# A change to a kernel

A Trainium2 kernel in Tile. Each change is traced through the code before it is run; then its result is given, and at the end why.

## The inputs

From the reference program:

~~~python
D_MODEL = 1024
BATCH = 1
SEQ = 256
DEPTH = 2
HEAD_DIM = 64
MOBA_HEADS = 4
DIFF_HEADS = 4
DSA_HEADS = 4
DIFF_V_DIM = 2 * HEAD_DIM
IDX_HEADS = 8
IDX_DIM = 64
MOBA_BLOCK = 256
MOBA_TOPK = 3
DSA_TOPK_MAX = 256
ROPE_THETA = 10000.0
EPS = 1e-6
Q_BLOCK = 128
MOBA_Q_CHUNK = 32
D_FF = -(-8 * D_MODEL // (3 * 256)) * 256
MOBA_W = MOBA_HEADS * HEAD_DIM
DIFF_QK_W = DIFF_HEADS * 2 * HEAD_DIM
DIFF_V_W = DIFF_HEADS * DIFF_V_DIM
DSA_W = DSA_HEADS * HEAD_DIM
IDX_Q_W = IDX_HEADS * IDX_DIM
MIX_W = MOBA_W + DIFF_V_W + DSA_W
IN_COLS = 3 * MOBA_W + 2 * DIFF_QK_W + DIFF_V_W + 3 * DSA_W + IDX_Q_W + IDX_DIM + IDX_HEADS
kernel_name = "hybrid_moba_diff_dsa_block"
_drawn_inputs = setup_inputs
def setup_inputs(seed: int = 0) -> dict:
    key = jax.random.key(seed)
    ks = jax.random.split(key, 12)
    f32 = jnp.float32
    def nrm(k, shape, scale):
        return jax.random.normal(k, shape, f32) * scale
    return {
        "x": nrm(ks[0], (BATCH, SEQ, D_MODEL), 1.0),
        "attn_norm_g": 1.0 + nrm(ks[1], (DEPTH, D_MODEL), 0.05),
        "w_in": nrm(ks[2], (DEPTH, D_MODEL, IN_COLS), D_MODEL ** -0.5),
        "q_norm_g": 1.0 + nrm(ks[3], (DEPTH, 3, HEAD_DIM), 0.05),
        "k_norm_g": 1.0 + nrm(ks[4], (DEPTH, 3, HEAD_DIM), 0.05),
        "diff_lambda": nrm(ks[5], (DEPTH, 4, HEAD_DIM), 0.1),
        "diff_subln_g": 1.0 + nrm(ks[6], (DEPTH, DIFF_V_DIM), 0.05),
        "w_out": nrm(ks[7], (DEPTH, MIX_W, D_MODEL), MIX_W ** -0.5),
        "ffn_norm_g": 1.0 + nrm(ks[8], (DEPTH, D_MODEL), 0.05),
        "w_gate": nrm(ks[9], (DEPTH, D_MODEL, D_FF), D_MODEL ** -0.5),
        "w_up": nrm(ks[10], (DEPTH, D_MODEL, D_FF), D_MODEL ** -0.5),
        "w_down": nrm(ks[11], (DEPTH, D_FF, D_MODEL), D_FF ** -0.5),
    }
def setup_inputs(seed=0):
    import zlib
    import numpy as np
    out = dict(_drawn_inputs(seed))
    spreads = {}
    factors = {}
    for name, (base, spread) in spreads.items():
        noise = np.random.default_rng([zlib.crc32(name.encode()), seed]).standard_normal(out[name].shape)
        drawn = base * np.exp(spread * noise) if base else spread * noise
        out[name] = __import__('jax').numpy.asarray(drawn.astype(out[name].dtype))
    for name, factor in factors.items():
        out[name] = (out[name] * factor).astype(out[name].dtype)
    return out
~~~

## The kernel

This version passes the check below. Lines that stand in the diff are not repeated here, as marked.

~~~python
import math
from contextlib import ExitStack
import concourse.bass as bass
import concourse.tile as tile
from concourse import mybir
from concourse.masks import make_identity
from concourse._compat import with_exitstack
F32 = mybir.dt.float32
F32R = mybir.dt.float32r
AF = mybir.ActivationFunctionType
OP = mybir.AluOpType
AX = mybir.AxisListType
P = 128
D = 1024
KT = D // P
S = 256
NT = S // P
HD = 64
DFF = 2816
FC = 256
NFC = DFF // FC
EPS = 1e-6
NEG = -1.0e30
NEG_IDX = -3.0e38
TOPK = S // 4
# ... lines 26 to 38 stand in the diff
    tc: tile.TileContext,
    x_in: bass.AP,
    attn_norm_g: bass.AP,
    w_in: bass.AP,
    q_norm_g: bass.AP,
    k_norm_g: bass.AP,
    diff_lambda: bass.AP,
    diff_subln_g: bass.AP,
    w_out: bass.AP,
    ffn_norm_g: bass.AP,
    w_gate: bass.AP,
    w_up: bass.AP,
    w_down: bass.AP,
    rope: bass.AP,
    causal: bass.AP,
    out: bass.AP,
):
    nc = tc.nc
    depth = w_in.shape[0]
    x_in = x_in[0]
    out = out[0]
    const = ctx.enter_context(tc.tile_pool(name="const", bufs=1))
    wraw = ctx.enter_context(tc.tile_pool(name="wraw", bufs=3))
    wsplit = ctx.enter_context(tc.tile_pool(name="wsplit", bufs=4))
    act = ctx.enter_context(tc.tile_pool(name="act", bufs=1))
    qk = ctx.enter_context(tc.tile_pool(name="qk", bufs=1))
    tmp = ctx.enter_context(tc.tile_pool(name="tmp", bufs=2))
    ps_acc = ctx.enter_context(tc.tile_pool(name="ps_acc", bufs=4, space=bass.MemoryType.PSUM))
    ps_wk = ctx.enter_context(tc.tile_pool(name="ps_wk", bufs=4, space=bass.MemoryType.PSUM))
    uid = [0]
    def nm(s):
        uid[0] += 1
        return f"{s}_{uid[0]}"
    def acc_bank():
        return ps_acc.tile([P, 512], F32, tag="acc", name=nm("acc"))
    def wk_bank():
        return ps_wk.tile([P, 512], F32, tag="wk", name=nm("wk"))
    xt = [act.tile([P, D], F32, tag=f"x{t}", name=f"x{t}") for t in range(NT)]
    for t in range(NT):
        nc.sync.dma_start(xt[t], x_in[t * P : (t + 1) * P, :])
    ident = const.tile([P, P], F32, tag="ident", name="ident")
    make_identity(nc, ident)
    grows = const.tile([2 * depth * KT + depth, P], F32, tag="grows", name="grows")
    nc.scalar.dma_start(grows[0 : depth * KT, :], attn_norm_g.rearrange("l (k p) -> (l k) p", p=P))
    nc.scalar.dma_start(
        grows[depth * KT : 2 * depth * KT, :], ffn_norm_g.rearrange("l (k p) -> (l k) p", p=P)
    )
    nc.scalar.dma_start(grows[2 * depth * KT :, :], diff_subln_g)
    ropes = const.tile([P, NT, 2, HD], F32, tag="ropes", name="ropes")
    nc.scalar.dma_start(ropes, rope.rearrange("(t p) s d -> p t s d", p=P))
    gqk = const.tile([P, 2, depth * 3 * HD], F32, tag="gqk", name="gqk")
    nc.scalar.dma_start(gqk[:, 0, :], q_norm_g.rearrange("l j d -> (l j d)").partition_broadcast(P))
    nc.scalar.dma_start(gqk[:, 1, :], k_norm_g.rearrange("l j d -> (l j d)").partition_broadcast(P))
    pens = const.tile([P, 2, S], F32, tag="pens", name="pens")
    nc.scalar.dma_start(pens, causal.rearrange("s p k -> p s k"))
    lamb = const.tile([P, depth, 4, HD], F32, tag="lamb", name="lamb")
    nc.scalar.dma_start(
        lamb.rearrange("p l f d -> p (l f d)"),
        diff_lambda.rearrange("l f d -> (l f d)").partition_broadcast(P),
    )
    nhalf = const.tile([P, 8], F32, tag="nhalf", name="nhalf")
    nc.gpsimd.memset(nhalf, -0.5)
    gcol = const.tile([P, 2 * depth * KT + depth], F32, tag="gcol", name="gcol")
    ngr = 2 * depth * KT + depth
    pg = wk_bank()
    nc.tensor.transpose(pg[:, :ngr], grows, ident[:ngr, :ngr])
    nc.vector.tensor_copy(gcol, pg[:, :ngr])
    nlam = const.tile([P, depth], F32, tag="nlam", name="nlam")
    lsum = const.tile([P, 2 * depth], F32, tag="lsum", name="lsum")
    lexp = const.tile([P, 2 * depth], F32, tag="lexp", name="lexp")
    ljunk = const.tile([P, HD], F32, tag="ljunk", name="ljunk")
    for l in range(depth):
        for e in range(2):
            nc.vector.tensor_tensor_reduce(
                ljunk, lamb[:, l, 2 * e, :], lamb[:, l, 2 * e + 1, :], scale=1.0, scalar=0.0,
                op0=OP.mult, op1=OP.add, accum_out=lsum[:, 2 * l + e : 2 * l + e + 1],
            )
    nc.scalar.activation(lexp, lsum, AF.Exp)
    for l in range(depth):
        lam_init = 0.8 - 0.6 * math.exp(-0.3 * l)
        nc.vector.scalar_tensor_tensor(
            nlam[:, l : l + 1], lexp[:, 2 * l + 1 : 2 * l + 2], -lam_init, lexp[:, 2 * l : 2 * l + 1],
            op0=OP.add, op1=OP.subtract,
        )
        c = 2 * depth * KT + l
        nc.vector.tensor_scalar_mul(gcol[:, c : c + 1], gcol[:, c : c + 1], 1.0 - lam_init)
# ... lines 125 to 133 stand in the diff
        n = len(kts) * w
        raw = wraw.tile([P, 2048], F32, tag="raw", name=nm("raw"))
        nc.sync.dma_start(
# ... lines 137 to 147 stand in the diff
            nc.sync.dma_start(
                rv[:, :, s, :],
                w[l, kts[0] * P : (kts[-1] + 1) * P, fc * FC : (fc + 1) * FC].rearrange(
# ... lines 151 to 159 stand in the diff
        nc.tensor.matmul(o, aH[:, kt, tok], wH[:, k, cols], start=start, stop=False)
        nc.tensor.matmul(o, aH[:, kt, tok], wL[:, k, cols], start=False, stop=False)
        nc.tensor.matmul(o, aL[:, kt, tok], wH[:, k, cols], start=False, stop=stop)
    def rsqrt_mean(dst, ssum, n, inv):
        nc.gpsimd.tensor_scalar(dst, ssum, inv, EPS, op0=OP.mult, op1=OP.add)
        nc.gpsimd.tensor_tensor(dst, dst, nhalf[:, :n], op=OP.pow)
    def norm_transpose(g0, hT, t):
        hH, hL = hT
        tok = slice(t * P, (t + 1) * P)
        for half in range(2):
            b = wk_bank().rearrange("p (k q) -> p k q", q=P)
            for j in range(4):
                kt = 4 * half + j
                nc.tensor.transpose(b[:, j, :], xt[t][:, kt * P : (kt + 1) * P], ident)
            xg = tmp.tile([P, 4, P], F32, tag="w2", bufs=4, name=nm("xg"))
            nc.vector.tensor_mul(
                xg, b, gcol[:, g0 + 4 * half : g0 + 4 * half + 4].unsqueeze(2).to_broadcast([P, 4, P])
            )
            ks = slice(4 * half, 4 * half + 4)
            nc.scalar.activation(hH[:, ks, tok], xg, AF.Copy)
            nc.vector.tensor_sub(hL[:, ks, tok], xg, hH[:, ks, tok].bitcast(F32))
        junk = tmp.tile([P, D], F32, tag="junk", name=nm("junk"), bufs=1)
        ss = tmp.tile([P, 1], F32, tag="ss", name=nm("ss"), bufs=4)
        nc.scalar.activation(junk, xt[t], AF.Square, accum_out=ss)
# ... lines 184 to 189 stand in the diff
        gl = gqk[:, :, l * 3 * HD : (l + 1) * 3 * HD].rearrange("p s (j d) -> p s j d", d=HD)
        for t in range(NT):
            for s in range(2):
# ... lines 193 to 227 stand in the diff
                dst, b, rx[t], cv.unsqueeze(1).to_broadcast([P, nh, HD]), op0=OP.mult, op1=OP.mult
            )
            for a, o in ((0, 32), (32, 0)):
                nc.vector.scalar_tensor_tensor(
                    bb[:, :nh, a : a + 32], b[:, :, o : o + 32], rx[t],
                    sv[:, a : a + 32].unsqueeze(1).to_broadcast([P, nh, 32]),
# ... lines 234 to 274 stand in the diff
            nc.vector.tensor_tensor_reduce(
# ... lines 276 to 514 stand in the diff
                nc.vector.scalar_tensor_tensor(
                    ff, b[:, FC : 2 * FC], r2[t], sg, op0=OP.mult, op1=OP.mult
                )
# ... lines 518 to 528 stand in the diff
                cs = slice(512 * hf, 512 * hf + 512)
                nc.vector.tensor_add(xt[t][:, cs], xt[t][:, cs], dacc[t][hf])
                if l == depth - 1:
                    nc.sync.dma_start(out[t * P : (t + 1) * P, cs], xt[t][:, cs])
_INS = [
    "x", "attn_norm_g", "w_in", "q_norm_g", "k_norm_g", "diff_lambda", "diff_subln_g",
    "w_out", "ffn_norm_g", "w_gate", "w_up", "w_down",
]
_OUTS = [((1, 256, 1024), "float32")]
def _tables():
    import numpy as np
    inv = (1.0 / np.power(10000.0, np.arange(0, HD, 2, dtype=np.float64) / HD)).astype(np.float32)
    ang = (np.arange(S, dtype=np.float32)[:, None] * inv[None, :]).astype(np.float64)
    c, s = np.cos(ang), np.sin(ang)
    rope = np.stack(
        [np.concatenate([c, c], 1), np.concatenate([-s, s], 1)], axis=1
    ).astype(np.float32)
    blk = np.tril(np.ones((P, P), bool))
    keep = np.concatenate([np.ones((P, P), bool), blk], axis=1)
    causal = np.stack(
        [np.where(keep, 0.0, NEG), np.where(keep, 0.0, NEG_IDX)]
    ).astype(np.float32)
    return {"rope": rope, "causal": causal}
def kernel(**inputs):
    import numpy as _np
    import concourse.bacc as _bacc
    import concourse.tile as _tile
    from concourse import mybir as _mybir
    from concourse.bass_utils import run_bass_kernel_spmd as _run
    nc = _bacc.Bacc("TRN2", target_bir_lowering=False, num_devices=1)
    arrays, args = {}, []
    named = {n: _np.ascontiguousarray(inputs[n]) for n in _INS}
    named.update(_tables())
    for name, a in named.items():
        arrays[f"in_{name}_dram"] = a
        args.append(
            nc.dram_tensor(f"in_{name}_dram", a.shape, _mybir.dt.from_np(a.dtype), kind="ExternalInput").ap()
        )
    for i, (shape, dtype) in enumerate(_OUTS):
        dt = _mybir.dt.from_np(_np.dtype(dtype))
        args.append(nc.dram_tensor(f"out_{i}_dram", shape, dt, kind="ExternalOutput").ap())
    with _tile.TileContext(nc) as tc:
        hybrid_block(tc, *args)
    r = _run(nc, [arrays], core_ids=[0])
    return r.results[0]["out_0_dram"]
~~~

## The check

Each version is built for the chip and then run in the instruction-level simulator with its race detector on. The run must end, and the outputs must be finite and agree with the reference within bounds. A version can fail by a data race, a semaphore race, a deadlock, NaN or inf, wrong values, a read of memory that it has not written, or a refusal by the build. The simulator fills memory that was never written with NaN and refuses most reads of bytes that still belong to an earlier tile. Tile gives a tile its slot at its first write; tiles of one tag take their slots in the order in which the code first writes them, while other ready work may be reordered; a deadlock over slots is found when the kernel is built.

## Change 1, to the kernel above

~~~diff
--- before.py
+++ after.py
@@ -26,13 +26,15 @@
 CHUNKS = {
     "idx": (3200, 3656),
     "sv_iq": (2816, 3200),
-    "sqk": (2304, 2816),
     "dq": (768, 1280),
     "dk": (1280, 1792),
+    "sqk": (2304, 2816),
+    "mqk": (0, 512),
     "dv": (1792, 2304),
-    "mqk": (0, 512),
     "mv": (512, 768),
 }
+OUT_ORDER = [(6, 7), (2, 3), (4, 5), (0, 1)]
+AHEAD = 3
 @with_exitstack
 def hybrid_block(
     ctx: ExitStack,
@@ -125,9 +127,8 @@
     def split(raw, n):
         h = wsplit.tile([P, 2048], F32R, tag="wh", name=nm("wh"))
         lo = wsplit.tile([P, 2048], F32R, tag="wl", name=nm("wl"))
-        with tc.high_priority():
-            nc.scalar.activation(h[:, :n], raw[:, :n], AF.Copy)
-            nc.vector.tensor_sub(lo[:, :n], raw[:, :n], h[:, :n].bitcast(F32))
+        nc.scalar.activation(h[:, :n], raw[:, :n], AF.Copy)
+        nc.vector.tensor_sub(lo[:, :n], raw[:, :n], h[:, :n].bitcast(F32))
         return h, lo
     def load_cols(src, kts, c0, c1):
         w = c1 - c0
@@ -137,11 +138,9 @@
             raw[:, :n].rearrange("p (k c) -> p k c", c=w),
             src[kts[0] * P : (kts[-1] + 1) * P, c0:c1].rearrange("(k p) c -> p k c", p=P),
         )
-        h, lo = split(raw, n)
-        v = lambda t: t[:, :n].rearrange("p (k c) -> p k c", c=w)
-        return v(h), v(lo)
+        return tuple(v[:, :n].rearrange("p (k c) -> p k c", c=w) for v in split(raw, n))
     def load_gu(l, fc, kts):
-        n = len(kts) * 512
+        n = len(kts) * 2 * FC
         raw = wraw.tile([P, 2048], F32, tag="raw", name=nm("raw"))
         rv = raw[:, :n].rearrange("p (k s c) -> p k s c", s=2, c=FC)
         for s, w in enumerate((w_gate, w_up)):
@@ -151,9 +150,44 @@
                     "(k p) c -> p k c", p=P
                 ),
             )
-        h, lo = split(raw, n)
-        v = lambda t: t[:, :n].rearrange("p (k c) -> p k c", c=512)
-        return v(h), v(lo)
+        return tuple(v[:, :n].rearrange("p (k c) -> p k c", c=2 * FC) for v in split(raw, n))
+    lo4, hi4 = [0, 1, 2, 3], [4, 5, 6, 7]
+    plan = []
+    for l in range(depth):
+        for name, (c0, c1) in CHUNKS.items():
+            for kts in ([lo4, hi4] if c1 - c0 > 256 else [lo4 + hi4]):
+                plan.append(((l, name, kts[0]), load_cols, (w_in[l], kts, c0, c1)))
+        for kts in OUT_ORDER:
+            plan.append(((l, "out", kts[0]), load_cols, (w_out[l], kts, 0, D)))
+        for fc in range(NFC + 1):
+            if fc < NFC:
+                for kts in (lo4, hi4):
+                    plan.append(((l, "gu", fc, kts[0]), load_gu, (l, fc, kts)))
+            if fc > 0:
+                plan.append(
+                    ((l, "down", fc - 1), load_cols, (w_down[l], [2 * fc - 2, 2 * fc - 1], 0, D))
+                )
+    where = {key: n for n, (key, _, _) in enumerate(plan)}
+    loaded = {}
+    issued = [0]
+    def weight(*key):
+        n = where[key]
+        while issued[0] < min(len(plan), n + 1 + AHEAD):
+            k, fn, args = plan[issued[0]]
+            loaded[k] = fn(*args)
+            issued[0] += 1
+        return loaded.pop(key)
+    side = []
+    def pump(n):
+        while n > 0 and side:
+            try:
+                next(side[0])
+                n -= 1
+            except StopIteration:
+                side.pop(0)
+    def drain():
+        while side:
+            pump(1)
     def mm3(o, aT, kt, tok, w, k, cols, start, stop):
         aH, aL = aT
         wH, wL = w
@@ -184,6 +218,16 @@
         r = tmp.tile([P, 1], F32, tag="rx", name=nm("rx"), bufs=4)
         rsqrt_mean(r, ss, 1, 1.0 / D)
         return r
+    def heads(ap):
+        return ap.rearrange("p (h d) -> p h d", d=HD)
+    def kspan(t):
+        return P * (t + 1)
+    def toks(t):
+        return slice(t * P, (t + 1) * P)
+    def causal_pen(t):
+        return pens[:, 0, S - kspan(t) :]
+    def bcast(ap, n):
+        return ap.unsqueeze(2).to_broadcast([P, ap.shape[1], n])
     for l in range(depth):
         rc = qk.tile([P, NT, 6, HD], F32, tag="rc", name=nm("rc"))
         rs = qk.tile([P, NT, 6, HD], F32, tag="rs", name=nm("rs"))
@@ -193,35 +237,35 @@
                 js = slice(3 * s, 3 * s + 3)
                 cc = ropes[:, t, 0, :].unsqueeze(1).to_broadcast([P, 3, HD])
                 nc.gpsimd.tensor_tensor(rc[:, t, js, :], gl[:, s], cc, op=OP.mult)
-                for e in range(2):
-                    a, b = (0, 32) if e == 0 else (32, 0)
+                for a, b in ((0, 32), (32, 0)):
                     sn = ropes[:, t, 1, a : a + 32].unsqueeze(1).to_broadcast([P, 3, 32])
                     nc.gpsimd.tensor_tensor(
                         rs[:, t, js, a : a + 32], gl[:, s, :, b : b + 32], sn, op=OP.mult
                     )
-        hH = act.tile([P, KT, S], F32R, tag="hH", name=nm("hH"))
-        hL = act.tile([P, KT, S], F32R, tag="hL", name=nm("hL"))
-        hT = (hH, hL)
-        mH = act.tile([P, KT, S], F32R, tag="mH", name=nm("mH"))
-        mL = act.tile([P, KT, S], F32R, tag="mL", name=nm("mL"))
+        hT = tuple(act.tile([P, KT, S], F32R, tag=f"h{e}", name=nm("h")) for e in "HL")
+        mT = tuple(act.tile([P, KT, S], F32R, tag=f"m{e}", name=nm("m")) for e in "HL")
+        mH, mL = mT
         rx = [norm_transpose(l * KT, hT, t) for t in range(NT)]
-        def project(name):
+        def project(name, post, pumps, t_outer=False):
             c0, c1 = CHUNKS[name]
             w = c1 - c0
-            if w <= 256:
-                units = [(load_cols(w_in[l], list(range(8)), c0, c1), range(8))]
-            else:
-                units = [
-                    (load_cols(w_in[l], [0, 1, 2, 3], c0, c1), range(0, 4)),
-                    (load_cols(w_in[l], [4, 5, 6, 7], c0, c1), range(4, 8)),
-                ]
-            for t in range(NT):
-                b = acc_bank()
-                tok = slice(t * P, (t + 1) * P)
-                for wt, kts in units:
-                    for k, kt in enumerate(kts):
-                        mm3(b[:, :w], hT, kt, tok, wt, k, slice(0, w), kt == 0, kt == KT - 1)
-                yield t, b
+            nk = 4 if w > 256 else 8
+            banks = [acc_bank() for _ in range(NT)]
+            units = {}
+            steps = [(u, t) for u in range(0, KT, nk) for t in range(NT)]
+            if t_outer:
+                steps.sort(key=lambda v: v[1])
+            for u, t in steps:
+                if u not in units:
+                    units[u] = weight(l, name, u)
+                for k in range(nk):
+                    mm3(
+                        banks[t][:, :w], hT, u + k, toks(t), units[u], k, slice(0, w),
+                        u + k == 0, u + k == KT - 1,
+                    )
+                if u + nk == KT:
+                    post(t, banks[t])
+                pump(pumps)
         def rope_apply(b, nh, t, cv, sv, dst):
             bb = tmp.tile([P, 8, HD], F32, tag="w2", bufs=4, name=nm("ropeb"))
             nc.vector.scalar_tensor_tensor(
@@ -234,41 +278,25 @@
                     op0=OP.mult, op1=OP.mult,
                 )
             nc.vector.tensor_add(dst, dst, bb[:, :nh, :])
-        def head_rstd(b, nh, t):
+        def head_rstd(b, n, t, dst):
             sq = tmp.tile([P, 8, HD], F32, tag="w2", bufs=4, name=nm("sq"))
-            nc.scalar.activation(sq[:, :nh, :], b, AF.Square, scale=rx[t])
+            nc.scalar.activation(sq[:, :n, :], b, AF.Square, scale=rx[t])
             ss = tmp.tile([P, 8], F32, tag="ssh", name=nm("ssh"), bufs=4)
-            nc.vector.tensor_reduce(ss[:, :nh], sq[:, :nh, :], axis=AX.X, op=OP.add)
-            return ss
-        def transpose_pairs(src, npair, dstT, t):
+            nc.vector.tensor_reduce(ss[:, :n], sq[:, :n, :], axis=AX.X, op=OP.add)
+            rsqrt_mean(dst, ss[:, :n], n, 1.0 / HD)
+        def transpose_pairs(src, dstTs, t):
             b = wk_bank().rearrange("p (k q) -> p k q", q=P)
-            for j in range(npair):
+            n = src.shape[1] // 2
+            for j in range(n):
                 nc.tensor.transpose(b[:, j, :], src[:, 2 * j : 2 * j + 2, :], ident)
-            nc.scalar.activation(dstT[:, :, t * P : (t + 1) * P], b[:, :npair, :], AF.Copy)
-        def do_q(b, nh, t, j, dstT, key):
-            ss = head_rstd(b, nh, t)
-            rq = qk.tile([P, 8], F32, tag=f"rq_{key}{t}", name=nm("rq"))
-            rsqrt_mean(rq[:, :nh], ss[:, :nh], nh, 1.0 / HD)
-            nc.gpsimd.tensor_scalar_mul(rq[:, :nh], rq[:, :nh], -(HD ** -0.5))
-            q = tmp.tile([P, 8, HD], F32, tag="qr", name=nm("qr"))
-            rope_apply(b, nh, t, rc[:, t, j], rs[:, t, j], q[:, :nh, :])
-            transpose_pairs(q, nh // 2, dstT, t)
-            return rq
-        def do_k(b, nh, t, j, dstT):
-            ss = head_rstd(b, nh, t)
-            rk = tmp.tile([P, 8], F32, tag="rk", name=nm("rk"), bufs=4)
-            rsqrt_mean(rk[:, :nh], ss[:, :nh], nh, 1.0 / HD)
-            k = tmp.tile([P, 8, HD], F32, tag="qr", name=nm("kr"))
-            rope_apply(b, nh, t, rc[:, t, 3 + j], rs[:, t, 3 + j], k[:, :nh, :])
-            nc.vector.tensor_mul(
-                k[:, :nh, :], k[:, :nh, :], rk[:, :nh].unsqueeze(2).to_broadcast([P, nh, HD])
-            )
-            transpose_pairs(k, nh // 2, dstT, t)
-        def heads(ap):
-            return ap.rearrange("p (h d) -> p h d", d=HD)
-        def kspan(t):
-            return P * (t + 1)
-        def softmax_exp(sc, t, pen, nrq, key):
+            at = 0
+            for dst in dstTs:
+                m = dst.shape[1]
+                nc.scalar.activation(dst[:, :, toks(t)], b[:, at : at + m, :], AF.Copy)
+                at += m
+        def neg_scale(rq, n):
+            nc.gpsimd.tensor_scalar_mul(rq[:, :n], rq[:, :n], -(HD ** -0.5))
+        def softmax_exp(sc, t, pen, nrq, se):
             n = kspan(t)
             sm = tmp.tile([P, S], F32, tag="sm", name=nm("sm"))
             mn = tmp.tile([P, 1], F32, tag="mn", name=nm("mn"), bufs=8)
@@ -276,239 +304,265 @@
                 sm[:, :n], sc, pen, scale=nrq, scalar=3.0e38, op0=OP.add, op1=OP.min, accum_out=mn
             )
             p = tmp.tile([P, S], F32, tag="p", name=nm("p"), bufs=4)
-            se = tmp.tile([P, 1], F32, tag="se", name=nm("se"), bufs=8)
             nc.scalar.activation(p[:, :n], sm[:, :n], AF.Exp, bias=mn, scale=-1.0, accum_out=se)
-            ri = tmp.tile([P, 1], F32, tag="ri", name=nm("ri"), bufs=8)
-            nc.vector.reciprocal(ri, se)
-            return p, ri
-        def score(qT, kT, pair, e, t, b, off):
+            return p
+        def score(qT, kT, pair, e, t, b):
             n = kspan(t)
             rows = slice(HD * e, HD * e + HD)
+            o = b[:, t * P : t * P + n]
             nc.tensor.matmul(
-                b[:, off : off + n], qT[rows, pair, t * P : (t + 1) * P], kT[rows, pair, :n],
-                start=True, stop=True,
+                o, qT[rows, pair, toks(t)], kT[rows, pair, :n], start=True, stop=True
             )
-            return b[:, off : off + n]
-        def probs_T(ps, key, bufs):
+            return o
+        def probs_T(ps, tag):
             b = wk_bank()
             nc.tensor.transpose(b[:, 0:P], ps[0][:, 0:P], ident)
             nc.tensor.transpose(b[:, P : 2 * P], ps[1][:, 0:P], ident)
             nc.tensor.transpose(b[:, 2 * P : 3 * P], ps[1][:, P : 2 * P], ident)
-            pT = tmp.tile([P, 3 * P], F32, tag=f"pT", name=nm("pT"), bufs=4)
+            pT = tmp.tile([P, 3 * P], F32, tag=tag, name=nm("pT"), bufs=4)
             nc.scalar.activation(pT, b[:, : 3 * P], AF.Copy)
             return pT
-        def plain_head(qT, kT, h, rqs, pen_of):
-            pair, e = h // 2, h % 2
-            ps = []
-            b = wk_bank()
+        def pv(o, pT, v, cols, t):
+            nc.tensor.matmul(o, pT[:, toks(t)], v[0][:, cols], start=True, stop=t == 0)
+            if t == 1:
+                nc.tensor.matmul(o, pT[:, 2 * P : 3 * P], v[1][:, cols], start=False, stop=True)
+        def plain_heads(qT, kT, rqs, pen_of, key):
+            se = [qk.tile([P, 4], F32, tag=f"se{t}", name=nm("se"), bufs=2) for t in range(NT)]
+            pTs = []
+            for h in range(4):
+                b = wk_bank()
+                ps = []
+                for t in range(NT):
+                    sc = score(qT, kT, h // 2, h % 2, t, b)
+                    ps.append(
+                        softmax_exp(sc, t, pen_of(t), rqs[t][:, h : h + 1], se[t][:, h : h + 1])
+                    )
+                yield
+                pTs.append(probs_T(ps, "pT"))
+                yield
             for t in range(NT):
-                sc = score(qT, kT, pair, e, t, b, t * P)
-                p, ri = softmax_exp(sc, t, pen_of(t), rqs[t][:, h : h + 1], "p")
-                nc.vector.tensor_scalar_mul(p[:, : kspan(t)], p[:, : kspan(t)], ri)
-                ps.append(p)
-            return probs_T(ps, "p", 4)
-        def plain_pv(pTs, v, pair, kt):
-            b = wk_bank()
-            for e in range(2):
-                rows = slice(HD * e, HD * e + HD)
-                cols = slice((2 * pair + e) * HD, (2 * pair + e + 1) * HD)
-                pT = pTs[e]
-                nc.tensor.matmul(b[rows, 0:S], v[0][:, cols], pT[:, 0:S], start=True, stop=False)
-                nc.tensor.matmul(
-                    b[rows, P:S], v[1][:, cols], pT[:, S : S + P], start=False, stop=True
+                nc.vector.reciprocal(se[t], se[t])
+            result[key] = (pTs, se)
+        def plain_pv(key, v, kt0):
+            pTs, ri = result[key]
+            for t in range(NT):
+                b = wk_bank()
+                for h in range(4):
+                    pv(b[:, h * HD : (h + 1) * HD], pTs[h], v, slice(h * HD, (h + 1) * HD), t)
+                on = tmp.tile([P, 4, HD], F32, tag="on", name=nm("on"))
+                nc.vector.tensor_mul(on, heads(b[:, :256]), bcast(ri[t], HD))
+                yield
+                b2 = wk_bank().rearrange("p (k q) -> p k q", q=P)
+                for j in range(2):
+                    nc.tensor.transpose(b2[:, j, :], on[:, 2 * j : 2 * j + 2, :], ident)
+                ks = slice(kt0, kt0 + 2)
+                nc.scalar.activation(mH[:, ks, toks(t)], b2[:, :2, :], AF.Copy)
+                nc.vector.tensor_sub(
+                    mL[:, ks, toks(t)], b2[:, :2, :], mH[:, ks, toks(t)].bitcast(F32)
                 )
-            nc.scalar.activation(mH[:, kt, :], b[:, 0:S], AF.Copy)
-            nc.vector.tensor_sub(mL[:, kt, :], b[:, 0:S], mH[:, kt, :].bitcast(F32))
-        causal_pen = lambda t: pens[:, 0, S - kspan(t) :] if t == 0 else pens[:, 0, :]
+                yield
+        result = {}
         iqT = qk.tile([P, 4, S], F32, tag="T4", bufs=2, name=nm("iqT"))
-        ikT = qk.tile([P, S], F32, tag="ikT", name=nm("ikT"))
-        iws = []
-        ones_c = lambda t: ropes[:, t, 0]
-        ones_s = lambda t: ropes[:, t, 1]
-        for t, b in project("idx"):
+        ikT = qk.tile([P, 1, S], F32, tag="ikT", name=nm("ikT"))
+        iws, sv, mv, dv, dpen = {}, {}, {}, {}, {}
+        def post_idx(t, b):
             q = tmp.tile([P, 8, HD], F32, tag="qr", name=nm("iqr"))
-            rope_apply(heads(b[:, 0:448]), 7, t, ones_c(t), ones_s(t), q[:, 0:7, :])
-            iw = qk.tile([P, 8], F32, tag=f"iw{t}", name=nm("iw"))
-            nc.vector.tensor_scalar(iw, b[:, 448:456], rx[t], 8.0 ** -0.5, op0=OP.mult, op1=OP.mult)
-            iws.append(iw)
+            rope_apply(heads(b[:, 0:448]), 7, t, ropes[:, t, 0], ropes[:, t, 1], q[:, 0:7, :])
+            iws[t] = qk.tile([P, 8], F32, tag=f"iw{t}", name=nm("iw"))
+            nc.vector.tensor_scalar(
+                iws[t], b[:, 448:456], rx[t], 8.0 ** -0.5, op0=OP.mult, op1=OP.mult
+            )
             nc.vector.tensor_copy(q[:, 7, :], q[:, 6, :])
-            wb = wk_bank().rearrange("p (k q) -> p k q", q=P)
-            for j in range(4):
-                nc.tensor.transpose(wb[:, j, :], q[:, 2 * j : 2 * j + 2, :], ident)
-            tok = slice(t * P, (t + 1) * P)
-            nc.scalar.activation(iqT[:, 1:4, tok], wb[:, 0:3, :], AF.Copy)
-            nc.scalar.activation(ikT[:, tok], wb[:, 3, :], AF.Copy)
-        sv = []
-        for t, b in project("sv_iq"):
-            v = qk.tile([P, 256], F32, tag=f"sv{t}", name=nm("sv"))
-            nc.scalar.activation(v, b[:, 0:256], AF.Copy, scale=rx[t])
-            sv.append(v)
+            transpose_pairs(q, [iqT[:, 1:4, :], ikT], t)
+        def post_sv_iq(t, b):
+            sv[t] = qk.tile([P, 256], F32, tag=f"sv{t}", name=nm("sv"))
+            nc.scalar.activation(sv[t], b[:, 0:256], AF.Copy, scale=rx[t])
             q = tmp.tile([P, 8, HD], F32, tag="qr", name=nm("iqr"))
-            rope_apply(heads(b[:, 256:384]), 2, t, ones_c(t), ones_s(t), q[:, 0:2, :])
-            transpose_pairs(q, 1, iqT[:, 0:1, :], t)
-        dpen = []
-        for t in range(NT):
+            rope_apply(heads(b[:, 256:384]), 2, t, ropes[:, t, 0], ropes[:, t, 1], q[:, 0:2, :])
+            transpose_pairs(q[:, 0:2, :], [iqT[:, 0:1, :]], t)
+        def indexer(t):
             n = kspan(t)
             sco = qk.tile([P, S], F32, tag=f"sco{t}", name=nm("sco"))
             per = 512 // n
-            groups = [[e + 2 * (g * per + i) for i in range(per)] for g in range(4 // per) for e in range(2)]
-            for hs in groups:
-                b = wk_bank()
-                for i, h in enumerate(hs):
-                    rows = slice(HD * (h % 2), HD * (h % 2) + HD)
-                    nc.tensor.matmul(
-                        b[:, i * n : (i + 1) * n], iqT[rows, h // 2, t * P : (t + 1) * P],
-                        ikT[rows, :n], start=True, stop=True,
-                    )
-                rl = tmp.tile([P, 512], F32, tag="w2", bufs=4, name=nm("rl"))
-                nc.scalar.activation(rl, b, AF.Relu, scale=HD ** -0.5)
-                for i, h in enumerate(hs):
-                    prev = sco[:, :n] if h else (pens[:, 1, S - n :] if t == 0 else pens[:, 1, :])
-                    nc.vector.scalar_tensor_tensor(
-                        sco[:, :n], rl[:, i * n : (i + 1) * n], iws[t][:, h : h + 1], prev,
-                        op0=OP.mult, op1=OP.add,
-                    )
+            first = True
+            for g in range(4 // per):
+                for e in range(2):
+                    hs = [e + 2 * (g * per + i) for i in range(per)]
+                    rows = slice(HD * e, HD * e + HD)
+                    b = wk_bank()
+                    for i, h in enumerate(hs):
+                        nc.tensor.matmul(
+                            b[:, i * n : (i + 1) * n], iqT[rows, h // 2, toks(t)], ikT[rows, 0, :n],
+                            start=True, stop=True,
+                        )
+                    rl = tmp.tile([P, 512], F32, tag="w2", bufs=4, name=nm("rl"))
+                    nc.scalar.activation(rl, b, AF.Relu, scale=HD ** -0.5)
+                    for i, h in enumerate(hs):
+                        nc.vector.scalar_tensor_tensor(
+                            sco[:, :n], rl[:, i * n : (i + 1) * n], iws[t][:, h : h + 1],
+                            pens[:, 1, S - n :] if first else sco[:, :n],
+                            op0=OP.mult, op1=OP.add,
+                        )
+                        first = False
+                    yield
             for _ in range(TOPK // 8):
                 m8 = tmp.tile([P, 8], F32, tag="m8", name=nm("m8"))
                 nc.vector.max(m8, sco[:, :n])
                 nc.vector.match_replace(sco[:, :n], m8, sco[:, :n], NEG_IDX)
-            pen = sco
-            nc.vector.tensor_scalar(pen[:, :n], sco[:, :n], -1.0e38, NEG, op0=OP.is_gt, op1=OP.mult)
-            nc.vector.tensor_add(pen[:, :n], pen[:, :n], causal_pen(t))
-            dpen.append(pen)
-        sqT = qk.tile([P, 2, S], F32, tag="qT2", name=nm("sqT"))
-        skT = qk.tile([P, 2, S], F32, tag="kT2", name=nm("skT"))
-        rq = []
-        for t, b in project("sqk"):
-            rq.append(do_q(heads(b[:, 0:256]), 4, t, 2, sqT, "s"))
-            do_k(heads(b[:, 256:512]), 4, t, 2, skT)
+                yield
+            nc.vector.tensor_scalar(sco[:, :n], sco[:, :n], -1.0e38, NEG, op0=OP.is_gt, op1=OP.mult)
+            nc.vector.tensor_add(sco[:, :n], sco[:, :n], causal_pen(t))
+            dpen[t] = sco[:, :n]
         dqT = qk.tile([P, 4, S], F32, tag="T4", bufs=2, name=nm("dqT"))
         dkT = qk.tile([P, 4, S], F32, tag="T4", bufs=2, name=nm("dkT"))
-        rqd = [do_q(heads(b), 8, t, 1, dqT, "d") for t, b in project("dq")]
-        for pair in range(2):
-            pTs = [
-                plain_head(sqT, skT, 2 * pair + e, rq, lambda t: dpen[t][:, : kspan(t)])
-                for e in range(2)
-            ]
-            plain_pv(pTs, sv, pair, 6 + pair)
-        for t, b in project("dk"):
-            do_k(heads(b), 8, t, 1, dkT)
-        aTs = []
-        for h in range(4):
-            a = []
-            bs = [wk_bank() for _ in range(2)]
+        rqd, rqs, rqm = {}, {}, {}
+        def post_dq(t, b):
+            rqd[t] = qk.tile([P, 8], F32, tag=f"rqd{t}", name=nm("rqd"))
+            head_rstd(heads(b), 8, t, rqd[t])
+            neg_scale(rqd[t], 8)
+            q = tmp.tile([P, 8, HD], F32, tag="qr", name=nm("qr"))
+            rope_apply(heads(b), 8, t, rc[:, t, 1], rs[:, t, 1], q)
+            transpose_pairs(q, [dqT], t)
+        def post_dk(t, b):
+            rk = tmp.tile([P, 8], F32, tag="rk", name=nm("rk"), bufs=4)
+            head_rstd(heads(b), 8, t, rk)
+            k = tmp.tile([P, 8, HD], F32, tag="qr", name=nm("kr"))
+            rope_apply(heads(b), 8, t, rc[:, t, 4], rs[:, t, 4], k)
+            nc.vector.tensor_mul(k, k, bcast(rk, HD))
+            transpose_pairs(k, [dkT], t)
+        def diff_heads():
+            aTs = []
+            for h in range(4):
+                bs = [wk_bank() for _ in range(2)]
+                a = []
+                for t in range(NT):
+                    n = kspan(t)
+                    se = tmp.tile([P, 2], F32, tag="sed", name=nm("sed"), bufs=8)
+                    p1, p2 = [
+                        softmax_exp(
+                            score(dqT, dkT, h, e, t, bs[e]), t, causal_pen(t),
+                            rqd[t][:, 2 * h + e : 2 * h + e + 1], se[:, e : e + 1],
+                        )
+                        for e in range(2)
+                    ]
+                    nc.vector.reciprocal(se, se)
+                    nc.vector.tensor_mul(se[:, 1:2], se[:, 1:2], nlam[:, l : l + 1])
+                    nc.vector.tensor_scalar_mul(p1[:, :n], p1[:, :n], se[:, 0:1])
+                    nc.vector.scalar_tensor_tensor(
+                        p1[:, :n], p2[:, :n], se[:, 1:2], p1[:, :n], op0=OP.mult, op1=OP.add
+                    )
+                    a.append(p1)
+                    yield
+                aTs.append(probs_T(a, "aT"))
+                yield
+            result["diff"] = aTs
+        def post_dv(t, b):
+            dv[t] = qk.tile([P, 512], F32, tag=f"dv{t}", name=nm("dv"))
+            nc.scalar.activation(dv[t], b, AF.Copy, scale=rx[t])
+        subg = gcol[:, 2 * depth * KT + l : 2 * depth * KT + l + 1]
+        def diff_pv():
+            aTs = result["diff"]
             for t in range(NT):
-                n = kspan(t)
-                es = []
-                for e in range(2):
-                    sc = score(dqT, dkT, h, e, t, bs[e], t * P)
-                    es.append(
-                        softmax_exp(sc, t, causal_pen(t), rqd[t][:, 2 * h + e : 2 * h + e + 1], "d")
-                    )
-                (p1, r1), (p2, r2) = es
-                nr2 = tmp.tile([P, 1], F32, tag="nr2", name=nm("nr2"), bufs=8)
-                nc.vector.tensor_mul(nr2, r2, nlam[:, l : l + 1])
-                nc.vector.tensor_scalar_mul(p1[:, :n], p1[:, :n], r1)
+                b = wk_bank().rearrange("p (h d) -> p h d", d=P)
+                for h in range(4):
+                    pv(b[:, h, :], aTs[h], dv, slice(h * P, (h + 1) * P), t)
+                sq = tmp.tile([P, 4, P], F32, tag="w2", bufs=4, name=nm("sqd"))
+                nc.scalar.activation(sq, b, AF.Square)
+                ss = tmp.tile([P, 8], F32, tag="ssh", name=nm("ssd"), bufs=4)
+                nc.vector.tensor_reduce(ss[:, :4], sq, axis=AX.X, op=OP.add)
+                ro = tmp.tile([P, 8], F32, tag="rk", name=nm("ro"), bufs=4)
+                rsqrt_mean(ro[:, :4], ss[:, :4], 4, 1.0 / P)
+                on = tmp.tile([P, 4, P], F32, tag="qr", name=nm("ond"))
+                nc.vector.tensor_mul(on, b, bcast(ro[:, :4], P))
+                yield
+                b2 = wk_bank().rearrange("p (h d) -> p h d", d=P)
+                for h in range(4):
+                    nc.tensor.transpose(b2[:, h, :], on[:, h, :], ident)
+                nc.scalar.activation(mH[:, 2:6, toks(t)], b2, AF.Copy, scale=subg)
                 nc.vector.scalar_tensor_tensor(
-                    p1[:, :n], p2[:, :n], nr2, p1[:, :n], op0=OP.mult, op1=OP.add
+                    mL[:, 2:6, toks(t)], b2, subg, mH[:, 2:6, toks(t)].bitcast(F32),
+                    op0=OP.mult, op1=OP.subtract,
                 )
-                a.append(p1)
-            aTs.append(probs_T(a, "d", 4))
-        dv = []
-        for t, b in project("dv"):
-            v = qk.tile([P, 512], F32, tag=f"dv{t}", name=nm("dv"))
-            nc.scalar.activation(v, b, AF.Copy, scale=rx[t])
-            dv.append(v)
-        subg = gcol[:, 2 * depth * KT + l : 2 * depth * KT + l + 1]
-        for t in range(NT):
-            b = wk_bank().rearrange("p (h d) -> p h d", d=P)
-            for h in range(4):
-                nc.tensor.matmul(
-                    b[:, h, :], aTs[h][:, t * P : (t + 1) * P], dv[0][:, h * P : (h + 1) * P],
-                    start=True, stop=t == 0,
-                )
-                if t == 1:
-                    nc.tensor.matmul(
-                        b[:, h, :], aTs[h][:, 2 * P : 3 * P], dv[1][:, h * P : (h + 1) * P],
-                        start=False, stop=True,
-                    )
-            sq = tmp.tile([P, 4, P], F32, tag="w2", bufs=4, name=nm("sqd"))
-            nc.scalar.activation(sq, b, AF.Square)
-            ss = tmp.tile([P, 8], F32, tag="ssh", name=nm("ssd"), bufs=4)
-            nc.vector.tensor_reduce(ss[:, :4], sq, axis=AX.X, op=OP.add)
-            ro = tmp.tile([P, 8], F32, tag="rk", name=nm("ro"), bufs=4)
-            rsqrt_mean(ro[:, :4], ss[:, :4], 4, 1.0 / P)
-            on = tmp.tile([P, 4, P], F32, tag="qr", name=nm("on"))
-            nc.vector.tensor_mul(on, b, ro[:, :4].unsqueeze(2).to_broadcast([P, 4, P]))
-            b2 = wk_bank().rearrange("p (h d) -> p h d", d=P)
-            for h in range(4):
-                nc.tensor.transpose(b2[:, h, :], on[:, h, :], ident)
-            tok = slice(t * P, (t + 1) * P)
-            nc.scalar.activation(mH[:, 2:6, tok], b2, AF.Copy, scale=subg)
-            nc.vector.scalar_tensor_tensor(
-                mL[:, 2:6, tok], b2, subg, mH[:, 2:6, tok].bitcast(F32),
-                op0=OP.mult, op1=OP.subtract,
-            )
-        mqT = qk.tile([P, 2, S], F32, tag="qT2", name=nm("mqT"))
-        mkT = qk.tile([P, 2, S], F32, tag="kT2", name=nm("mkT"))
-        rqm = []
-        for t, b in project("mqk"):
-            rqm.append(do_q(heads(b[:, 0:256]), 4, t, 0, mqT, "m"))
-            do_k(heads(b[:, 256:512]), 4, t, 0, mkT)
-        pTm = [plain_head(mqT, mkT, h, rqm, causal_pen) for h in range(4)]
-        mv = []
-        for t, b in project("mv"):
-            v = qk.tile([P, 256], F32, tag=f"sv{t}", name=nm("mv"))
-            nc.scalar.activation(v, b[:, 0:256], AF.Copy, scale=rx[t])
-            mv.append(v)
-        for pair in range(2):
-            plain_pv(pTm[2 * pair : 2 * pair + 2], mv, pair, pair)
+                yield
+        def post_qk(j, rq, qT, kT):
+            def post(t, b):
+                r8 = qk.tile([P, 8], F32, tag=f"r8{j}{t}", name=nm("r8"))
+                head_rstd(heads(b), 8, t, r8)
+                q = tmp.tile([P, 8, HD], F32, tag="qr", name=nm("qkr"))
+                rope_apply(heads(b[:, 0:256]), 4, t, rc[:, t, j], rs[:, t, j], q[:, 0:4])
+                rope_apply(heads(b[:, 256:512]), 4, t, rc[:, t, 3 + j], rs[:, t, 3 + j], q[:, 4:8])
+                nc.vector.tensor_mul(q[:, 4:8], q[:, 4:8], bcast(r8[:, 4:8], HD))
+                neg_scale(r8, 4)
+                rq[t] = r8
+                transpose_pairs(q, [qT, kT], t)
+            return post
+        sqT, skT = [qk.tile([P, 2, S], F32, tag=f"{c}T2", name=nm("sT")) for c in "qk"]
+        def post_mv(t, b):
+            mv[t] = qk.tile([P, 256], F32, tag=f"mv{t}", name=nm("mv"))
+            nc.scalar.activation(mv[t], b[:, 0:256], AF.Copy, scale=rx[t])
+        project("idx", post_idx, 0, True)
+        project("sv_iq", post_sv_iq, 0)
+        side += [indexer(0), indexer(1)]
+        project("dq", post_dq, 4)
+        project("dk", post_dk, 4)
+        side.append(diff_heads())
+        project("sqk", post_qk(2, rqs, sqT, skT), 3)
+        drain()
+        side.append(plain_heads(sqT, skT, rqs, lambda t: dpen[t], "dsa"))
+        mqT, mkT = [qk.tile([P, 2, S], F32, tag=f"{c}T2", name=nm("mT")) for c in "qk"]
+        project("mqk", post_qk(0, rqm, mqT, mkT), 2)
+        drain()
+        side += [plain_pv("dsa", sv, 6), plain_heads(mqT, mkT, rqm, causal_pen, "moba")]
+        project("dv", post_dv, 4)
+        drain()
+        side.append(diff_pv())
+        project("mv", post_mv, 4)
+        drain()
+        side.append(plain_pv("moba", mv, 0))
         banks = [[acc_bank() for _ in range(2)] for _ in range(NT)]
-        order = [(6, 7), (2, 3), (4, 5), (0, 1)]
-        units = [load_cols(w_out[l], list(k), 0, D) for k in order]
+        units = {}
         for part in ((0, 1), (2, 3)):
             for t in range(NT):
-                tok = slice(t * P, (t + 1) * P)
                 for u in part:
-                    for k, kt in enumerate(order[u]):
+                    if u not in units:
+                        units[u] = weight(l, "out", OUT_ORDER[u][0])
+                    for k, kt in enumerate(OUT_ORDER[u]):
                         for hf in range(2):
                             mm3(
-                                banks[t][hf], (mH, mL), kt, tok, units[u], k,
+                                banks[t][hf], mT, kt, toks(t), units[u], k,
                                 slice(512 * hf, 512 * hf + 512),
                                 u == 0 and k == 0, u == 3 and k == 1,
                             )
+                    pump(2)
         for t in range(NT):
             for hf in range(2):
                 cs = slice(512 * hf, 512 * hf + 512)
                 nc.vector.tensor_add(xt[t][:, cs], xt[t][:, cs], banks[t][hf])
-        h2H = act.tile([P, KT, S], F32R, tag="hH", name=nm("h2H"))
-        h2L = act.tile([P, KT, S], F32R, tag="hL", name=nm("h2L"))
-        h2T = (h2H, h2L)
+        h2T = tuple(act.tile([P, KT, S], F32R, tag=f"h{e}", name=nm("h2")) for e in "HL")
         r2 = [norm_transpose((depth + l) * KT, h2T, t) for t in range(NT)]
         dacc = [[None, None], [None, None]]
-        def down(fc, hTs, wd):
+        def down(fc, fT):
+            wd = weight(l, "down", fc)
             for t in range(NT):
                 for k in range(2):
                     for hf in range(2):
                         if dacc[t][hf] is None:
                             dacc[t][hf] = acc_bank()
                         mm3(
-                            dacc[t][hf], hTs, k, slice(t * P, (t + 1) * P), wd, k,
-                            slice(512 * hf, 512 * hf + 512),
+                            dacc[t][hf], fT, k, toks(t), wd, k, slice(512 * hf, 512 * hf + 512),
                             fc == 0 and k == 0, fc == NFC - 1 and k == 1,
                         )
         pending = None
         for fc in range(NFC):
-            units = [load_gu(l, fc, [0, 1, 2, 3]), load_gu(l, fc, [4, 5, 6, 7])]
-            fT = qk.tile([P, 4, S], F32R, tag="T4", name=nm("fT"), bufs=2)
-            fH, fL = fT[:, 0:2, :], fT[:, 2:4, :]
+            units = [weight(l, "gu", fc, kts[0]) for kts in (lo4, hi4)]
+            f4 = qk.tile([P, 4, S], F32R, tag="T4", name=nm("fT"), bufs=2)
+            fH, fL = f4[:, 0:2, :], f4[:, 2:4, :]
             for t in range(NT):
-                tok = slice(t * P, (t + 1) * P)
                 b = wk_bank()
                 for u, wt in enumerate(units):
                     for k in range(4):
                         kt = 4 * u + k
-                        mm3(b, h2T, kt, tok, wt, k, slice(0, 512), kt == 0, kt == KT - 1)
+                        mm3(b, h2T, kt, toks(t), wt, k, slice(0, 512), kt == 0, kt == KT - 1)
                 sg = tmp.tile([P, FC], F32, tag="sm", name=nm("sg"))
                 nc.scalar.activation(sg, b[:, 0:FC], AF.Silu, scale=r2[t])
                 ff = tmp.tile([P, FC], F32, tag="p", name=nm("ff"), bufs=4)
@@ -518,11 +572,11 @@
                 bt = wk_bank().rearrange("p (k q) -> p k q", q=P)
                 for k in range(2):
                     nc.tensor.transpose(bt[:, k, :], ff[:, k * P : (k + 1) * P], ident)
-                nc.scalar.activation(fH[:, :, tok], bt[:, 0:2, :], AF.Copy)
-                nc.vector.tensor_sub(fL[:, :, tok], bt[:, 0:2, :], fH[:, :, tok].bitcast(F32))
+                nc.scalar.activation(fH[:, :, toks(t)], bt[:, 0:2, :], AF.Copy)
+                nc.vector.tensor_sub(fL[:, :, toks(t)], bt[:, 0:2, :], fH[:, :, toks(t)].bitcast(F32))
             if pending is not None:
                 down(*pending)
-            pending = (fc, (fH, fL), load_cols(w_down[l], [2 * fc, 2 * fc + 1], 0, D))
+            pending = (fc, (fH, fL))
         down(*pending)
         for t in range(NT):
             for hf in range(2):
~~~

### Trace

1. Hunks in order.
- `CHUNKS` is reordered; `OUT_ORDER` and `AHEAD = 3` are new.
- `split` loses `high_priority`; the loaders are rewritten (tags raw, wh, wl).
- `plan`, `weight`, `side`, `pump` and `drain` are new.
- Helpers `heads`, `kspan`, `toks`, `causal_pen` and `bcast` are added.
- `project` takes two acc banks, a `post` and a pump count.
- `head_rstd`, `transpose_pairs`, `softmax_exp` and `probs_T` change; new tags are aT, se0/se1, sed, on, mv0/mv1, rqd0/rqd1, r8*.
- Plain attention is normalised after PV; indexer, diff and plain heads become generators.
- The out projection pumps `plain_pv("moba")`; the FFN takes its weights through `weight`.

2. Plan against use. `CHUNKS` gives idx, sv_iq, dq, dk, sqk, mqk, dv, mv, and the `project` calls come in that order. Widths above 256 give keys 0 and 4 with `nk = 4`; mv (256) gives key 0 with `nk = 8`. Out keys are 6, 2, 4, 0. FFN plan: gu0 lo/hi, gu1 lo/hi, down0, gu2, down1, ..., gu10, down9, down10. The code takes gu0, then gu1 and down0, and ends with down10 after the loop. Every key is popped once. Tile widths are 4*456, 4*384, 4*512, 8*256 and 2*1024, all at most 2048.

3. Do the loads ahead lock the four wh/wl slots? `weight` of unit n issues up to n+3, so four are held. In FFN chunk 0, asking for unit n+1 issues n+4, whose split needs the slot of n, and n is still to be read for t=0 and t=1. The t=1 matmuls need h2T, unit n and a wk bank. A wk bank needs Silu and copies on ScalarE, but those do not depend on split n+4. The split is not ready, and other ready work may pass it. No dependence leads from a read of n back to load n+4. In idx with `t_outer`, the t=1 read of unit 0 comes after load 4 is issued and likewise needs nothing from it. Raw slots follow the splits, n+3 after n. No cycle.

4. T4 has two slots: iqT, dqT, dkT. Is iqT finished before dkT is written? `indexer(0)` has 2+8 yields and `indexer(1)` 4+8. dq pumps 16, which passes the last indexer matmul at pump 14. dkT is first written at dk step 2. The remaining selection steps end within dk, and `dpen` is set before the DSA heads. Reads of iqT come first.

5. qT2 and kT2 have one slot each. During mqk, steps (0,t0) and (0,t1) pump DSA heads 0 and 1. At (4,t0), `post` writes mqT before heads 2 and 3 have read sqT. Does this lock? The ScalarE copy waits for the release of sqT, holding one wk bank W. Head 2 then needs a score bank and a probability bank; `post(1)` transposes into W', also held; head 3 needs its score bank. wk order is W, b2, pT2, W', b3, pT3. With W and W' held, two of four banks remain. b2 and pT2 are released by softmax and copy, which do not depend on mqT. Head 3's scores need only sqT, skT and one bank. The qr tiles are released by their transposes and the acc banks by rope. After head 3 scores, sqT is released and both copies run. The code order is awkward, but the graph is acyclic as long as unready work is passed.

6. Other tiles live across yields. `diff_heads` keeps two wk banks over its t=0 yield; sqk pumps 3, exactly one head, so its posts fall between heads. Tag p: diff uses p1,p2 for two t, four tiles in four slots. pT: the four DSA tiles are read by `plain_pv("dsa")`, which precedes the MoBA heads in `side`. aT has four slots of its own, kept until `diff_pv`. se has two slots per t. on and the diff qr tile cross one yield while `post_mv` takes neither.

7. Are mH/mL complete before they are read? kt 6,7 and 2..5 are drained before the out projection. `plain_pv("moba")` has four yields; `pump(2)` stands inside `for u`, so after t=0,u=0 and t=0,u=1 all four pieces are emitted, the last writing `toks(1)`. kt 0,1 are read at u=3 in part (2,3), later. The generator is exhausted by the third pump, so `side` is empty at layer 1. The dictionary entries `result["dsa"]`, `["diff"]` and `["moba"]` are each set before a drain returns.

8. Values. pT columns are t0 keys 0, t1 keys 0, t1 keys 1; `pv` uses `toks(t)` with v[0] and `2*P:3*P` with v[1], correct. Output has queries on partitions, so 1/se per head column is the right normaliser, and each row sum includes the maximum, exp(0)=1. Transposed pairs land at kt0+j. Is a PSUM group broken? Each `pv` group finishes before the next `start` in the bank; the Trainium skill's PSUM page says a start clears bits, not data. Project groups sit in separate banks. The indexer order keeps head 0 first, so `first` equals the old test. `post_idx` sends pairs 0..2 to iqT 1:4 and pair 3 to ikT; `post_sv_iq` fills iqT 0. `post_qk` takes rstd over eight heads, scales k with columns 4:8 and negates only 0:4. Rope rows are j and 3+j, dk row 4.

9. Row tiles: scores for e=0 and e=1 go to separate banks, and each indexer bank uses one e. The PSUM page's warning about different row tiles in one bank is respected.

10. SBUF in bytes: const 9760, wraw 24576, wsplit 65536, act 40960. qk: rc/rs 6144, T4 8192, ikT 1024, iw 64, sv 2048, mv 2048, sco 2048, qT2/kT2 4096, dv 4096, small 320: 30080. tmp: w2 8192, junk 4096, qr 4096, sm 2048, p 4096, pT 6144, aT 6144, on 2048, small 1088: 37952. Total 208864 against about 208 KiB (by the Trainium skill's SBUF page). It fits with about 4,000 bytes left. PSUM is 4+4 banks.

11. Engines: GpSimd gets only SBUF operands (ss, r8, rqd); PSUM is read by ScalarE and VectorE, one PSUM tensor per VectorE instruction. se columns are all written before `reciprocal`: four heads, or both e.

12. Forecast: no fault was found. The riskiest access is the mqT copy waiting on sqT, closed by `score` in heads 2 and 3 needing only sqT, skT and one of the two remaining wk banks. Some risk stays with slot scheduling and the tight SBUF total. The version is expected to pass.

Verdict before the run: it passes the check (chance of passing: 80 in 100).

### Result

The version passed the check.

## Why change 1 passed

A near version deadlocked:

~~~text
DeadlockException: Deadlock detected!
Tile pT_278_1116 (needed by I-1117, InstActivation from kernel.py::323) is waiting for a slot of tag 'pT' of pool 'tmp' (bufs=6); all of that tag's slots are held by pT_161_756, pT_179_810, pT_207_897, pT_232_978, pT_250_1021, pT_259_1052.
Tile wh_379_1495 (needed by I-1497, InstActivation from kernel.py::130) is waiting for a slot of tag 'wh' of pool 'wsplit' (bufs=4); all of that tag's slots are held by wh_298_1182, wh_327_1280, wh_352_1356, wh_373_1464.
[cut]
~~~

From that version to this one:

~~~diff
--- before.py
+++ after.py
@@ -315,10 +315,10 @@
             )
             return o
-        def probs_T(ps):
+        def probs_T(ps, tag):
             b = wk_bank()
             nc.tensor.transpose(b[:, 0:P], ps[0][:, 0:P], ident)
             nc.tensor.transpose(b[:, P : 2 * P], ps[1][:, 0:P], ident)
             nc.tensor.transpose(b[:, 2 * P : 3 * P], ps[1][:, P : 2 * P], ident)
-            pT = tmp.tile([P, 3 * P], F32, tag="pT", name=nm("pT"), bufs=6)
+            pT = tmp.tile([P, 3 * P], F32, tag=tag, name=nm("pT"), bufs=4)
             nc.scalar.activation(pT, b[:, : 3 * P], AF.Copy)
             return pT
@@ -339,5 +339,5 @@
                     )
                 yield
-                pTs.append(probs_T(ps))
+                pTs.append(probs_T(ps, "pT"))
                 yield
             for t in range(NT):
@@ -454,5 +454,5 @@
                     a.append(p1)
                     yield
-                aTs.append(probs_T(a))
+                aTs.append(probs_T(a, "aT"))
                 yield
             result["diff"] = aTs
~~~

The place most easily broken is the long life of the transposed differential probabilities. `diff_heads` makes four tiles before the first `drain()`, and only `diff_pv` reads them, after `project("dv", ...)`. Between those points `plain_heads(..., "dsa")` makes four more. They are read only by `plain_pv("dsa", sv, 6)`, a generator added once all four exist. Eight tiles are therefore live together.

The near version gave them one tag with `bufs=6`. Its message has `pT_278_1116` waiting while six `pT` tiles hold the slots, likely four differential and the first two DSA tiles. The third DSA tile cannot get a slot until a reader runs. `plain_pv("dsa")` needs the third and fourth tiles. `diff_pv` stands later, and its wk banks likely queue behind those of the blocked work. The `wh` wait in the message is likely downstream.

Here `aTs.append(probs_T(a, "aT"))` and `pTs.append(probs_T(ps, "pT"))` give each family four slots. The MoBA tiles reuse the `pT` slots, but `side += [plain_pv("dsa", sv, 6), plain_heads(mqT, mkT, rqm, causal_pen, "moba")]` puts the readers of the old tiles first. The rule, slots given at first write in code order within a tag, comes from Tile's stated behaviour, and the message shows it at work.

The trace in hindsight. Step 6 decided it: "aT has four slots of its own, kept until `diff_pv`", with `plain_pv("dsa")` ahead of the MoBA heads. Step 12 instead ranked the mqT copy waiting on sqT as the riskiest access; the near run shows slots of the probability tiles locking. The recount agrees: 22 indexer yields, 16 pumps in dq, four yields in `plain_pv`, and 208864 bytes, leaving about 4,000. Steps 3 and 5 rested on unready work being passed by ready work; the build settles that no slot cycle remains there. The bank argument of step 9 rests on the code and the PSUM page; nothing shown says that this check tests it, and the chip was not run.

To carry over. When a change defers the readers of tiles into generators, count for each tag the tiles live from first write to last reader across every interleaved producer. Compare that count with `bufs`, and check that the readers that free a slot do not need a tile still waiting for one.
